# A change to a kernel

A Trainium2 kernel in raw Bass. Each change is traced through the code before it is run; then its result is given, and at the end why.

## The inputs

From the reference program:

~~~python
D_MODEL = 1024
BATCH = 1
SEQ = 512
DEPTH = 1
SSD_EXPAND = 2
D_INNER = SSD_EXPAND * D_MODEL
SSD_HEAD_DIM = 64
SSD_HEADS = D_INNER // SSD_HEAD_DIM
SSD_GROUPS = 8
SSD_STATE = 128
SSD_CONV = 5
SSD_CHUNK = 128
CONV_DIM = D_INNER + 2 * SSD_GROUPS * SSD_STATE
ATTN_HEAD_DIM = 64
ATTN_Q_HEADS = D_MODEL // ATTN_HEAD_DIM
ATTN_KV_HEADS = 4
ATTN_WIDTH = ATTN_Q_HEADS * ATTN_HEAD_DIM
KV_WIDTH = ATTN_KV_HEADS * ATTN_HEAD_DIM
WINDOW = 128
BLOCK = 128
N_BUCKETS = 32
MAX_DISTANCE = 128
D_FF = 4 * D_MODEL
EPS = 1e-6
IN_SPLITS = (D_INNER, CONV_DIM, 2 * SSD_HEADS, ATTN_WIDTH, KV_WIDTH, KV_WIDTH, 2 * D_MODEL)
N_IN = sum(IN_SPLITS)
DEPTH_2 = 2
N_A_LAYERS = DEPTH_2 // 2
N_B_LAYERS = DEPTH_2 - N_A_LAYERS
CHUNK = 128
A_WIDTH = 2 * D_MODEL
A_GROUPS = 8
A_GROUP_CH = A_WIDTH // A_GROUPS
HEAD_DIM = 64
N_Q_HEADS = D_MODEL // HEAD_DIM
N_KV_HEADS = 4
Q_PER_KV = N_Q_HEADS // N_KV_HEADS
B_WIDTH = N_Q_HEADS * HEAD_DIM
KV_WIDTH_2 = N_KV_HEADS * HEAD_DIM
def setup_inputs(seed=0):
    out = dict(first_inputs(seed))
    for name, value in second_inputs(seed + 1).items():
        if name != "x":
            out[name + "_2"] = value
    return out
def setup_inputs(seed=0):
    import zlib
    import numpy as np
    out = dict(_drawn_inputs(seed))
    spreads = {}
    factors = {'attn_sink': 8.0, 'a_ln_g_2': 3.626, 'a_ln_b_2': 8.0}
    for name, (base, spread) in spreads.items():
        noise = np.random.default_rng([zlib.crc32(name.encode()), seed]).standard_normal(out[name].shape)
        drawn = base * np.exp(spread * noise) if base else spread * noise
        out[name] = __import__('jax').numpy.asarray(drawn.astype(out[name].dtype))
    for name, factor in factors.items():
        out[name] = (out[name] * factor).astype(out[name].dtype)
    return out
~~~

## The kernel

This version passes the check below. Parts that the changes do not touch are left out, as marked.

~~~python
from contextlib import ExitStack
import math
import numpy as np
import concourse.bass as bass
from concourse import mybir
F32 = mybir.dt.float32
FR = mybir.dt.float32r
ALU = mybir.AluOpType
ACT = mybir.ActivationFunctionType
AX = mybir.AxisListType
P = 128
TOK = 512
NT = TOK // P
# ... lines 14 to 17 left out
G = 8
R = 4
HP = 64
GW = R * HP
NH = G * R
# ... lines 23 to 29 left out
PC = {}
# ... lines 31 to 34 left out
    PC[_name] = _n
    _n += _w
NPAR = _n
C_ID, C_U, C_L, C_SLOPE = 0, 128, 256, 384
NCONST = 400
class Chain:
    def __init__(self, eng, sem):
        self.eng, self.sem, self.n, self.i, self.n0, self.per = eng, sem, 0, None, 0, 0
# ... lines 43 to 47 left out
    def count(self, ins):
        self.n += 1
        ins.then_inc(self.sem, 1)
# ... lines 51 to 54 left out
        self.i, self.per, self.n0 = i, per, self.n
# ... lines 56 to 58 left out
def two_blocks(nc, d, out):
    ctx = ExitStack()
    with ctx:
        map_start = (nc.sbuf_base + 31) // 32 * 32
        def at(name, offset, shape, dt=F32):
            return nc.alloc_sbuf_tensor_at(name, shape, dt, offset=map_start + offset)
        def sem(name):
            return ctx.enter_context(nc.semaphore(name))
        KB = 1024
        A0, B0, W0, RAW0, X0, R0, C0 = 0, 32 * KB, 96 * KB, 128 * KB, 144 * KB, 160 * KB, 198 * KB
# ... lines 69 to 75 left out
        par = at("par", C0 + 1600, [P, NPAR])
# ... lines 77 to 79 left out
        cs_sb = at("cs_sb", c_at + 1 * KB, [P, NT, 64])
        e_cs = at("e_cs", c_at + 2 * KB, [P, NT, 64])
        e_st = at("e_st", c_at + 3 * KB, [P, NT, 64])
        dec = at("dec", c_at + 4 * KB, [P, 2, 2, NH])
        small = at("small", c_at + 4 * KB + 512, [P, 80])
        ssq = at("ssq", c_at + 5 * KB - 192, [P, NT * G])
        assert c_at + 5 * KB - 192 + 128 <= 212863
        ident = const[:, C_ID:C_ID + P]
        mask_u = const[:, C_U:C_U + P]
        mask_l = const[:, C_L:C_L + P]
        def col(name, i, n=1):
            return par[:, PC[name] + i:PC[name] + i + n]
        xn0 = at("xn0", B0, [P, NT, DM])
        junk0 = at("junk0", B0 + 16 * KB, [P, DM])
        wdt_raw = at("wdt_raw", B0 + 20 * KB, [P, KT, 64])
# ... lines 95 to 101 stand in the diff
        ones = at("ones", B0 + 41 * KB, [P, P])
        dt_t = at("dt_t", B0 + 42 * KB, [64, TOK])
        y_all = at("y_all", X0, [P, NT, DI])
        x_tok = at("x_tok", B0, [P, NT, GW])
# ... lines 106 to 109 left out
        dmat = [at(f"dmat{h}", B0 + (20 + 4 * h) * KB, [P, 2, TOK]) for h in range(R)]
# ... lines 111 to 114 left out
        u_raw = at("u_raw", R0 + 16 * KB, [P, 4, TOK])
        u_acc = at("u_acc", R0 + 24 * KB, [P, 4, TOK])
        e_buf = [at("e_buf0", R0 + 32 * KB, [P, TOK]), at("e_buf1", R0 + 34 * KB, [P, TOK])]
# ... lines 118 to 153 left out
        wsT = at("wsT", R0 + 32 * KB, [P, G, P])
        junk2 = at("junk2", B0, [P, DI])
        ws_cur = at("ws_cur", R0 + 36 * KB, [P, 2, P])
        class Spare:
            def __init__(self, name, hi, lo):
                self.tiles_hi = [at(f"{name}_hi{k}", o, [P, NCOL], FR) for k, o in enumerate(hi)]
                self.tiles_lo = [at(f"{name}_lo{k}", o, [P, NCOL], FR) for k, o in enumerate(lo)]
# ... lines 161 to 163 left out
                return self.tiles_lo[k][:, :] if k < len(self.tiles_lo) else w_lo[:, k, :]
        NSP = 6
        spare1 = Spare("spare1", [B0 + (16 + 2 * k) * KB for k in range(KT)], [B0 + (48 + 2 * k) * KB for k in range(NSP)])
        spare2 = Spare("spare2", [B0 + 2 * k * KB for k in range(KT)], [B0 + o * KB for o in (34, 36, 38, 42, 44, 46)])
# ... lines 168 to 174 stand in the diff
        lo_done = sem("lo_done")
        step_done = sem("step_done")
        bank_full = sem("bank_full")
        bank_free = sem("bank_free")
        def one_up(count):
            return count + 1
        def load_quarter(eng, p, q):
            if isinstance(p, int):
                src = d["w_stream"][p, q]
            else:
                src = d["w_stream"][bass.ds(p, 1), q].rearrange("o p n -> p (o n)")
            eng.dma_start(raw[:, 2 * q:2 * q + 2, :].rearrange("p k n -> p (k n)"), src) \
               .then_inc(raw_landed[q], 16)
        def make_hi(eng, p, k, first=False):
# ... lines 189 to 192 left out
            eng.activation(w_hi[:, k, :], raw[:, k, :], ACT.Copy).then_inc(hi_done, 1)
        def make_lo(eng, p, k):
            eng.wait_ge(hi_done, p * 8 + k + 1)
            eng.tensor_tensor(w_lo[:, k, :], raw[:, k, :], w_hi[:, k, :].bitcast(F32),
                              ALU.subtract).then_inc(lo_done, 1)
        def spare_hi(eng, spare, p, k):
            if k % 2 == 0:
                eng.wait_ge(raw_landed[k // 2], (p + 1) * 16)
            eng.activation(spare.hi(k), raw[:, k, :], ACT.Copy).then_inc(hi_done, 1)
        def spare_lo(eng, spare, p, k):
# ... lines 203 to 205 left out
            eng.tensor_tensor(spare.lo(k), raw[:, k, :], spare.hi(k).bitcast(F32), ALU.subtract).then_inc(lo_done, 1)
        def next_hi(eng, p, k):
# ... lines 208 to 210 left out
            eng.activation(w_hi[:, k, :], raw[:, k, :], ACT.Copy).then_inc(hi_done, 1)
        def main_step(eng, p, k, act_hi, act_lo, feature_major, og, first=True, last=True, free_wait=True,
                      before=None, after=None):
            eng.wait_ge(lo_done, p * 8 + k + 1)
            for m in range(4):
                if first and k == 0 and free_wait:
                    eng.wait_ge(bank_free, (og - 1) * 4 + m + 1)
# ... lines 218 to 233 left out
        def part_step(eng, p, k, act_hi, act_lo, feature_major, og, part, first=True, last=True, spare=None):
# ... lines 235 to 239 left out
            for m in range(4) if feature_major else part:
                if first and k == 0 and not (feature_major and part[0]):
                    eng.wait_ge(bank_free, (og - 1) * 4 + m + 1)
# ... lines 243 to 249 left out
                for n, (lhs, rhs) in enumerate(passes):
                    mm = eng.matmul(out, lhs, rhs, start=(first and k == 0 and n == 0), stop=(last and k == KT - 1 and n == 2))
# ... lines 252 to 254 left out
                elif last and k == KT - 1 and (end or not feature_major):
# ... lines 256 to 260 left out
                eng.wait_ge(step_done, p * 8 + 8)
        x_landed = [sem(f"x_landed{m}") for m in range(NT)]
        par_landed, const_landed, wdt_landed = sem("par_landed"), sem("const_landed"), sem("wdt_landed")
        rel_landed = sem("rel_landed")
# ... lines 265 to 271 stand in the diff
            def __init__(self, name, src, outs, tiles=KT, src_col=0, banks=(0, 1)):
                self.src, self.outs, self.tiles, self.src_col, self.banks = src, outs, tiles, src_col, banks
                self.turned, self.hi, self.ready = sem(name + "_turned"), sem(name + "_hi"), sem(name + "_ready")
            def pe(self, eng, ks=None, norm=None):
                for k in ks if ks is not None else range(self.tiles):
# ... lines 277 to 279 left out
                    for m in range(NT):
# ... lines 281 to 283 left out
                        t = eng.transpose(b[:, m * P:m * P + P], self.src[:, m, c:c + P], ident)
                    t.then_inc(self.turned, 1)
            def act(self, eng, ks=None):
                for k in ks if ks is not None else range(self.tiles):
                    eng.wait_ge(self.turned, k + 1)
                    for gain, hi, lo in self.outs:
                        eng.activation(hi(k), ab[self.banks[k % 2]][:, :], ACT.Copy, scale=gain(k)).then_inc(self.hi, 1)
            def dve(self, eng, ks=None):
                for k in ks if ks is not None else range(self.tiles):
                    eng.wait_ge(self.hi, (k + 1) * len(self.outs))
                    for gain, hi, lo in self.outs:
                        eng.scalar_tensor_tensor(lo(k), ab[self.banks[k % 2]][:, :], gain(k), hi(k).bitcast(F32),
                                                 ALU.mult, ALU.subtract).then_inc(self.ready, 1)
        HALVES = ((0, 1), (2, 3))
        class HalfOperand:
# ... lines 299 to 303 left out
            def at(self, i):
                return i % KT, slice(i // KT * 2 * P, i // KT * 2 * P + 2 * P)
# ... lines 306 to 314 left out
            def act(self, eng, i):
                k, t = self.at(i)
                eng.wait_ge(self.turned, i + 1)
                for gain, hi, lo in self.outs:
                    eng.activation(hi(k)[:, t], self.bank(i)[:, 0:2 * P], ACT.Copy, scale=gain(k)).then_inc(self.hi, 1)
            def dve(self, eng, i):
                k, t = self.at(i)
                eng.wait_ge(self.hi, (i + 1) * len(self.outs))
                for gain, hi, lo in self.outs:
                    eng.scalar_tensor_tensor(lo(k)[:, t], self.bank(i)[:, 0:2 * P], gain(k), hi(k)[:, t].bitcast(F32),
                                             ALU.mult, ALU.subtract).then_inc(self.ready, 1)
# ... lines 326 to 330 left out
        class RowNorm:
# ... lines 332 to 361 left out
            def pool(self, eng):
                eng.wait_ge(norm_ms, self.i + 1)
                v = small[:, self.s:self.s + NT]
                eng.tensor_tensor(v, v, minus_half.broadcast_to((P, NT)), ALU.pow).then_inc(norm_rs, 1)
# ... lines 366 to 374 left out
        class Residual:
# ... lines 376 to 379 left out
            def dve_take(self, eng, n, add=False, og=None, p=None, ms=range(NT)):
                og = self.og + n if og is None else og
                p = self.p + (n + 1) * self.np - 1 if p is None else p
                for m in ms:
                    wait_full(eng, p, og, m)
                    f = fb[:, m, n * NCOL:(n + 1) * NCOL]
                    if add:
                        eng.tensor_tensor(f, f, mb[m][:, :], ALU.add).then_inc(bank_free, 1)
                    else:
                        eng.tensor_copy(f, mb[m][:, :]).then_inc(bank_free, 1)
            def act_sq(self, eng, n, og=None, ms=range(NT)):
                og = self.og + n if og is None else og
                for m in ms:
                    i = n * NT + m
                    eng.wait_ge(bank_free, og * 4 + m + 1)
# ... lines 395 to 418 left out
        def row_bcast(ap, off, n):
            return bass.AP(ap.tensor, off, [[0, P], [1, n]])
        norm0 = RowNorm(0, xn0, junk0, 4)
        op0 = NormOperand("op0", xn0, [to_a(lambda k: col("pre_mix", k))])
# ... lines 423 to 444 stand in the diff
            return v.unsqueeze(3).broadcast_to((P, cn, R, HP))
        NORMED = G - 2
        def norm_group(eng, g):
            y = y_all[:, :, g * GW:(g + 1) * GW]
            f = ssq[:, g * NT:(g + 1) * NT].unsqueeze(2).broadcast_to((P, NT, GW))
# ... lines 450 to 457 stand in the diff
            b = ab[2 + bank]
            for c in range(NT):
                cs = slice(c * P, c * P + P)
                if part == 1:
                    x = eng.matmul(b[:, cs], u_acc[:, 2, cs], c_st[:, cs], start=True, stop=True)
# ... lines 463 to 477 stand in the diff
                    x = eng.matmul(ab[c // 2][:, (c % 2) * GW + r * HP:(c % 2) * GW + r * HP + HP],
# ... lines 479 to 485 stand in the diff
            eng.wait_ge(aux_free[bank], g * 5 + (3, 4, 4)[i])
            for n in (2 * i, 2 * i + 1):
                c, dr = OFF[n]
                h = c - 1 if dr == 0 else 2 - c
                x = eng.matmul(ab[2 + bank][:, (n % 2) * GW:(n % 2) * GW + GW], c_st[:, c * P:c * P + P], hst[:, h, dr, :],
                               start=True, stop=True)
            x.then_inc(off_full, 1)
# ... lines 493 to 497 left out
        class Attention:
# ... lines 499 to 506 left out
            def act_take_kv(self, eng, p, og):
                for m in range(4):
                    wait_full(eng, p, og, m)
                    dst = kt_sb[:, m, :] if m < 2 else vt_sb[:, m - 2, :]
                    eng.activation(dst, mb[m][:, :], ACT.Copy).then_inc(bank_free, 1)
            def pe_turn_v(self, eng, og):
                for j in range(2):
                    eng.wait_ge(bank_free, og * 4 + 3 + j)
# ... lines 515 to 517 left out
            def act_v(self, eng):
                for j in range(2):
                    eng.wait_ge(v_turned, self.b + j + 1)
                    eng.activation(v_sb[:, :, j * P:j * P + P], ab[j][:, :].rearrange("p (c n) -> p c n", c=NT),
                                   ACT.Copy).then_inc(v_in, 1)
            def act_take_k(self, eng, j):
                eng.wait_ge(logits, one_up(j * 32 + self.b * 32))
                for half in range(2):
                    rows = slice(half * HP, half * HP + HP)
                    for to in (half, 1 - half):
                        eng.activation(self.k_hh[half][to * HP:to * HP + HP, :],
                                       kt_sb[rows, bass.ds(j, 1), :].rearrange("p o n -> p (o n)"), ACT.Copy).then_inc(k_hi, 1)
            def dve_take_k(self, eng, j):
                for half in range(2):
                    rows = slice(half * HP, half * HP + HP)
                    eng.wait_ge(k_hi, j * 4 + (self.b * 4 + 2 * half + 2))
                    for to in (half, 1 - half):
                        eng.tensor_tensor(self.k_ll[half][to * HP:to * HP + HP, :], kt_sb[rows, bass.ds(j, 1), :].rearrange("p o n -> p (o n)"),
                                          self.k_hh[half][rows, :].bitcast(F32), ALU.subtract).then_inc(k_lo, 1)
            def act_take_q(self, eng, j, p, og):
                for m in range(4):
                    wait_full(eng, p, og, m)
                    for half in range(2):
                        rows = slice(half * HP, half * HP + HP)
                        eng.activation(self.q_hl[half][rows, m, :], mb[m][rows, :], ACT.Copy, scale=0.125).then_inc(q_hi, 1)
            def dve_take_q(self, eng, j):
                for m in range(4):
# ... lines 545 to 549 left out
                    lo.then_inc(bank_free, 1)
            def pe_logits(self, eng, j, t, c, og):
                half, r = t // 4, t % 4
                if t < 4 and c == 0:
                    eng.wait_ge(bank_free, og * 4 + (t + 1))
# ... lines 555 to 612 left out
            def act_exp(self, eng, j, t, cs):
# ... lines 614 to 620 left out
                for c in cs:
                    eng.activation(pr[t % 2][:, c, 0:self.w], lg[t % 2][:, c, 0:self.w], ACT.Exp,
                                   bias=small[:, ng + c:ng + c + 1],
                                   accum_out=small[:, sm + c:sm + c + 1]).then_inc(exp_done, 1)
                if NT - 1 in cs:
                    eng.activation(small[:, 44 + 4 * (t % 2):48 + 4 * (t % 2)], small[:, ng:ng + NT], ACT.Exp,
                                   bias=self.sink_col(j, t)).then_inc(sink_exp, 1)
# ... lines 628 to 718 left out
        def dve_turn(dve, ch, res, norm, op, **take):
# ... lines 720 to 722 left out
            def scale(m):
# ... lines 724 to 820 left out
        def _(pool):
# ... lines 822 to 833 left out
            def ssd_pool(gp, half):
                g = gp * 2 + half
                for dr in range(2):
                    pool.wait_ge(xdt_done, g * 2 + dr + 1)
                    pool.tensor_tensor(xw[:, dr].rearrange("p c (r q) -> p c r q", r=R), xdt[:, dr].rearrange("p c (r q) -> p c r q", r=R),
                                       per_head(e_st, 0, NT, dr, g), ALU.mult).then_inc(xw_done, 1)
# ... lines 840 to 854 left out
            pool.tensor_tensor(f, f, minus_half.broadcast_to((P, NORMED * NT)), ALU.pow).then_inc(y_rs, 1)
# ... lines 856 to 860 left out
            pool.tensor_tensor(f, f, minus_half.broadcast_to((P, (G - NORMED) * NT)), ALU.pow).then_inc(y_rs, 1)
# ... lines 862 to 871 left out
            pool.tensor_tensor(v, v, minus_half.broadcast_to((P, NT)), ALU.pow).then_inc(v_rs, 1)
# ... lines 873 to 882 left out
        def _(act):
# ... lines 884 to 887 left out
            def load(dst, src, signal):
                act.dma_start(dst, src).then_inc(signal, 16)
# ... lines 890 to 900 left out
            act.activation(wdt_hi[:, :, :], wdt_raw[:, :, :], ACT.Copy).then_inc(dt_w_hi, 1)
# ... lines 902 to 904 left out
            act.wait_ge(dt_pe, 1)
            act.activation(dt_t[:, :], ab[2][0:64, :], ACT.Copy).then_inc(dt_act, 1)
            act.wait_ge(dt_dve, 1)
            act.activation(sp_t[2][:, :, :], sp_t[1][:, :, :], ACT.Exp, scale=-1.0).then_inc(dt_act, 1)
            act.activation(sp_t[7][:, 0, :], col("a_log", 0, 64), ACT.Exp).then_inc(dt_act, 1)
            hi(1, range(0, 5))
            act.wait_ge(dt_pe, 3)
            act.activation(cs_sb[:, :, :].rearrange("p c h -> p (c h)"), ab[1][:, 0:256], ACT.Copy).then_inc(dt_act, 1)
            act.wait_ge(dt_act, 4)
            act.activation(e_cs[:, :, :], cs_sb[:, :, :], ACT.Exp).then_inc(dt_act, 1)
            tot = ab[0][:, 0:256].rearrange("p (c h) -> p c h", h=64)
            for step in range(2):
                for dr in range(2):
                    c = 1 + step if dr == 0 else 2 - step
                    act.activation(dec[:, step, dr, :], tot[:, c, dr * NH:(dr + 1) * NH], ACT.Exp).then_inc(dt_act, 1)
# ... lines 920 to 927 stand in the diff
            def take_x(p):
# ... lines 929 to 934 stand in the diff
                act.activation(c_st[:, :] if m == 3 else u_acc[:, m, :], u_acc[:, m, :], ACT.Silu).then_inc(silu_done, 1)
            def take_turned(g, part):
                act.wait_ge(turned, g * 4 + part + 1)
                if part == 0:
                    act.activation(b_tok[:, :, :].rearrange("p c n -> p (c n)"), ab[2][:, :], ACT.Copy).then_inc(aux_free[0], 1)
                else:
                    t = part - 2
# ... lines 942 to 960 stand in the diff
                def slots(a, b):
                    for s in range(a, b):
                        q = half * 12 + s
# ... lines 964 to 988 stand in the diff
                        act.activation(sz[:, m, :], mb[m][:, :], ACT.Silu).then_inc(bank_free, 1)
                slots(7, 8)
                if not last:
                    silu(g + 1, 0)
                    act.wait_ge(off_full, g * 3 + 3)
                    silu(g + 1, 1)
# ... lines 995 to 1005 stand in the diff
                act.wait_ge(gated, g + 1)
                for c in range(NT):
                    if c:
                        act.wait_ge(y_sq, g * 4 + c)
                    act.activation(sq_t[:, :], y_group(g)[:, c, :], ACT.Square,
                                   accum_out=ssq[:, bass.ds(g * NT + c, 1)]).then_inc(y_sq, 1)
            with act.Fori(0, 3) as gp:
                ssd_act(gp, 0)
                ssd_act(gp, 1)
            ssd_act(3, 0)
            ssd_act(3, 1)
            op_y.act(act, [0, 1])
            for k in range(14):
                hi(P_SSD + 1 + k // 8, [k % 8])
                op_y.act(act, [k + 2])
            hi(P_SSD + 2, [6, 7])
            hi(P_SSD + 3, [0, 1])
# ... lines 1023 to 1025 left out
            with act.Fori(0, 2) as j:
                act.wait_ge(step_done, 8 * P_QG)
                act.wait_ge(biased, one_up(j * 32))
                act.wait_ge(rel_stored, 16)
                act.dma_start(bias8[:, :, :], rel_bias(j)).then_inc(bias_landed, 16)
                act.wait_ge(bank_free, j * 8 + 4 * O_QG)
# ... lines 1032 to 1038 left out
                for m in range(4):
                    act.wait_ge(bank_free, j * 8 + (4 * (O_QG + 1) + m + 1))
                    act.activation(gt[:, m, :], gt[:, m, :], ACT.Tanh, scale=0.5).then_inc(g_tanh, 1)
            for n in range(2):
                if n == 0:
                    act.wait_ge(bank_free, 4 * O_GA)
                    load_bgate(2)
                    hi(P_GA + 1)
                if n == 0:
                    act.wait_ge(bank_free, 4 * (O_GA + 1))
# ... lines 1049 to 1055 left out
                for m in range(4):
                    act.wait_ge(bank_free, 4 * (O_GA + n) + m + 1)
                    c = slice(n * NCOL, (n + 1) * NCOL)
                    act.activation(ga[:, m, c], ga[:, m, c], ACT.Tanh, scale=0.5).then_inc(ga_tanh, 1)
# ... lines 1060 to 1070 left out
            for h in range(2):
                base, ob = P_MLP + 8 * h, O_MLP + 6 * h
                hi(base + 1, range(7) if h else [6])
                with act.Fori(0, 4) as i:
                    for m in range(4):
                        wait_full(act, i + base, i + ob, m)
                        act.wait_ge(f_ready, one_up(i * 4 + 16 * h))
                        act.activation(relu[:, m, :], mb[m][:, :], ACT.Relu).then_inc(bank_free, 1)
                    make_hi(act, i + (base + 1), 7)
                    for m in range(4):
                        act.wait_ge(f_sq, i * 4 + (16 * h + m + 1))
                        act.activation(f_hi[:, bass.ds(i * 4 + m, 1), :].rearrange("p o t -> p (o t)"), relu[:, m, :], ACT.Copy).then_inc(f_act, 1)
# ... lines 1083 to 1099 left out
            for n in range(4):
                for m in range(4):
                    wait_full(act, P_V + n, O_V + n, m)
                    act.activation(vv[:, m, n * NCOL:(n + 1) * NCOL], mb[m][:, :], ACT.Gelu_apprx_tanh,
                                   accum_out=small[:, 64 + n * 4 + m:65 + n * 4 + m]).then_inc(bank_free, 1)
# ... lines 1105 to 1151 left out
            with act.Fori(0, 2) as j:
# ... lines 1153 to 1158 left out
                for m in range(4):
                    act.wait_ge(bank_free, j * 8 + (4 * (O_QZ + 1) + m + 1))
                    act.wait_ge(z_gate, one_up(j * 4))
                    act.activation(gt[:, m, :], mix[:, m, bass.ds(j * NCOL, NCOL)], ACT.Tanh, scale=0.5).then_inc(z_tanh, 1)
# ... lines 1163 to 1169 left out
        def _(pe):
            def panel(p, og, operand, feature_major, ready=None, first=True, last=True, free_wait=True, aux=None, k_off=0):
                for k in range(KT):
# ... lines 1173 to 1175 left out
                    main_step(pe, p, k, h, l, feature_major, og, first, last, free_wait)
# ... lines 1177 to 1206 left out
            x.then_inc(dt_pe, 1)
            def dt_under(k):
                if k == 0:
                    pe.wait_ge(dt_act, 1)
                    for c in range(NT):
                        x = pe.transpose(ab[3][:, c * 64:c * 64 + 64], dt_t[:, c * P:c * P + P], ident[0:64, 0:64])
                    x.then_inc(dt_pe, 1)
                elif k == 5:
                    pe.wait_ge(dt_dve, 2)
                    for c in range(NT):
                        pe.matmul(ab[1][:, c * 64:c * 64 + NH], mask_u, sp_t[5][:, c, 0:NH], start=True, stop=True)
                        pe.matmul(ab[1][:, c * 64 + NH:c * 64 + 64], mask_l, sp_t[5][:, c, NH:64], start=True, stop=True)
                    pe.wait_ge(ones_set, 2)
                    pe.matmul(ab[0][:, 0:256], ones[:, :], sp_t[5][:, :, :].rearrange("p c h -> p (c h)"), start=True, stop=True).then_inc(dt_pe, 1)
                elif k == 7:
                    pe.wait_ge(dt_act, 4)
                    for c in range(NT):
                        x = pe.transpose(ab[2][0:64, c * P:c * P + P], cs_sb[:, c, :], ident)
                    x.then_inc(dt_pe, 1)
                    pe.wait_ge(rel_landed, 32)
# ... lines 1227 to 1242 stand in the diff
                last = isinstance(gp, int) and half == 1
                for s in range(12):
                    q = half * 12 + s
                    p = gp * 3 + (P_Z + q // 8)
# ... lines 1247 to 1258 stand in the diff
            ssd_pe(3, 0)
            ssd_pe(3, 1)
            def fo(k):
                return f_hi[:, k, :], f_lo[:, k, :]
# ... lines 1263 to 1265 left out
            pe.wait_ge(gated, G)
# ... lines 1267 to 1376 left out
        def _(dve):
# ... lines 1378 to 1383 left out
            bias = par[:, PC["dt_bias"]:PC["dt_bias"] + 64].unsqueeze(1).broadcast_to((P, NT, 64))
            dve.wait_ge(dt_pe, 2)
            ch(dve.tensor_tensor(t[0], ab[3][:, 0:256].rearrange("p (c h) -> p c h", h=64), bias, ALU.add))
            dve.scalar_tensor_tensor(t[1], t[0], -1.0, t[0], ALU.mult, ALU.max).then_inc(dt_dve, 1)
            dve.wait_ge(dt_act, 3)
# ... lines 1389 to 1396 left out
            ch(dve.tensor_scalar(t[4], t[4], 2.0, None, ALU.mult))
            ch(dve.scalar_tensor_tensor(dt_sb[:, :, :], t[0], 0.0, t[4], ALU.max, ALU.add))
            a_row = sp_t[7][:, 0, :].unsqueeze(1).broadcast_to((P, NT, 64))
# ... lines 1400 to 1407 stand in the diff
                def tap(m, k):
# ... lines 1409 to 1417 stand in the diff
                    for m in two:
                        ch.wait(0 if k == 4 and m == two[1] else 1)
                        acc = u_acc[:, m, o0:o1_]
                        ins = dve.scalar_tensor_tensor(acc, u_raw[:, m, i0:i0 + o1_ - o0], tap(m, k), acc, ALU.mult, ALU.add)
                        if k == 4:
                            ins.then_inc(conv_done, 1)
                        else:
                            ch.count(ins)
            def mask_cb(g):
                dve.wait_ge(turned, g * 4 + 2)
                for dr, mask in enumerate((mask_u, mask_l)):
                    i = dve.tensor_tensor(cb_m[:, dr, :].rearrange("p (c l) -> p c l", c=NT), ab[3][:, :].rearrange("p (c l) -> p c l", c=NT),
                                          mask.unsqueeze(1).broadcast_to((P, NT, P)), ALU.mult)
                    if dr:
# ... lines 1432 to 1450 stand in the diff
                def take_states(i):
                    dve.wait_ge(states_full, g * 3 + (i + 1))
                    bank = ab[2 + i % 2]
                    h = hst[:, i]
                    if i == 0:
                        dve.tensor_copy(h.rearrange("p a n -> p (a n)"), bank[:, :]).then_inc(aux_free[0], 1)
                        dve.wait_ge(aux_free[0], g * 5 + 3)
                        return
                    dd = dec[:, i - 1, :, bass.ds(g * R, R)].unsqueeze(3).broadcast_to((P, 2, R, HP))
                    ch(dve.tensor_tensor(h.rearrange("p a (r q) -> p a r q", r=R), hst[:, i - 1].rearrange("p a (r q) -> p a r q", r=R), dd, ALU.mult))
                    h = h.rearrange("p a n -> p (a n)")
                    dve.tensor_tensor(h, h, bank[:, :], ALU.add).then_inc(aux_free[i % 2], 1)
                    dve.wait_ge(aux_free[i % 2], g * 5 + (3 + i // 2))
                def take_off(i):
                    bank = (i + 1) % 2
                    dve.wait_ge(off_full, g * 3 + (i + 1))
                    for n in (2 * i, 2 * i + 1):
                        c, dr = OFF[n]
                        b = ab[2 + bank][:, (n % 2) * GW:(n % 2) * GW + GW].rearrange("p (r q) -> p r q", r=R)
                        ec = e_cs[:, c, bass.ds(g * R + dr * NH, R)].unsqueeze(2).broadcast_to((P, R, HP))
                        ins = dve.tensor_tensor(off_t[:, n % 2, :].rearrange("p (r q) -> p r q", r=R), b, ec, ALU.mult)
                        if n % 2:
                            ins.then_inc(aux_free[bank], 1)
                            dve.wait_ge(aux_free[bank], g * 5 + (4, 5, 5)[i])
# ... lines 1475 to 1479 left out
                        y = y_group(g)[:, OFF[n][0], :]
                        ch(dve.tensor_tensor(y, y, off_t[:, n % 2, :], ALU.add))
                dve.wait_ge(aux_free[0], g * 5 + 2)
                dve.wait_ge(aux_free[1], g * 5 + 2)
# ... lines 1484 to 1506 stand in the diff
                    y2 = y_group(g)[:, 2 * t2:2 * t2 + 2, :]
                    ch(dve.tensor_tensor(y2, y2, ab[t2][:, :].rearrange("p (c n) -> p c n", c=2), ALU.add))
                dve.wait_ge(bank_free, gp * 12 + (4 * O_Z + 4))
# ... lines 1510 to 1516 stand in the diff
                ssd_group(gp, 1)
                ch.leave(3)
            def group_ms(g0, g1):
                dve.wait_ge(y_sq, 4 * g1)
# ... lines 1521 to 1525 left out
            group_ms(NORMED, G)
# ... lines 1527 to 1529 left out
            for g in range(NORMED, G):
                norm_group(dve, g)
            op_y.dve(dve, range(4, 16))
            for n in range(2):
                for m in range(NT):
                    wait_full(dve, P_SSD + 2 * n + 1, O_SSD + n, m)
                    dve.tensor_copy(mix[:, m, n * NCOL:(n + 1) * NCOL], mb[m][:, :]).then_inc(bank_free, 1)
            dve.wait_ge(bank_free, 4 * (O_SSD + 2))
# ... lines 1538 to 1541 left out
            with dve.Fori(0, 2) as j:
# ... lines 1543 to 1548 left out
                for m in range(NT):
                    wait_full(dve, j * 2 + (P_QG + 1), j * 2 + (O_QG + 1), m)
                    dve.tensor_tensor(gt[:, m, :], mb[m][:, :], bgate[:, :], ALU.add).then_inc(bank_free, 1)
# ... lines 1552 to 1558 left out
            for n in range(2):
                dve.wait_ge(bg_landed, 16 * (3 + n))
                for m in range(NT):
                    wait_full(dve, P_GA + n, O_GA + n, m)
                    dve.tensor_tensor(ga[:, m, n * NCOL:(n + 1) * NCOL], mb[m][:, :], bgate[:, :], ALU.add).then_inc(bank_free, 1)
                if n == 0:
                    op_o1.dve(dve)
            for n in range(2):
                for m in range(NT):
# ... lines 1568 to 1572 left out
                    dve.scalar_tensor_tensor(gt[:, m, :], ga[:, m, c], 1.0, mb[m][:, :], ALU.add, ALU.mult).then_inc(bank_free, 1)
                    dve.wait_ge(bank_free, 4 * (O_AO + n) + m + 1)
# ... lines 1575 to 1580 left out
            for h in range(2):
                base, ob = P_MLP + 8 * h, O_MLP + 6 * h
                with dve.Fori(0, 4) as i:
                    for m in range(4):
                        dve.wait_ge(bank_free, i * 4 + (4 * ob + m + 1))
                        dve.tensor_tensor(relu[:, m, :], relu[:, m, :], relu[:, m, :], ALU.mult).then_inc(f_sq, 1)
                    for m in range(4):
                        dve.wait_ge(f_act, i * 4 + (16 * h + m + 1))
                        tile = bass.ds(i * 4 + m, 1)
                        dve.tensor_tensor(f_lo[:, tile, :].rearrange("p o t -> p (o t)"), relu[:, m, :],
                                          f_hi[:, tile, :].rearrange("p o t -> p (o t)").bitcast(F32), ALU.subtract).then_inc(f_ready, 1)
# ... lines 1592 to 1595 left out
            dve.wait_ge(bank_free, 4 * (O_V + 4))
# ... lines 1597 to 1606 left out
            for m in range(NT):
                row = vv[:, m, :]
# ... lines 1609 to 1687 left out
    def add(m, rows=0):
# ... lines 1689 to 1740 left out
def packed_params(w):
    par = np.zeros((P, NPAR), np.float32)
# ... lines 1743 to 1777 left out
~~~

## The check

Each version is built for the chip and then run in the instruction-level simulator with its race detector on. The run must end, and the outputs must be finite and agree with the reference within bounds. A version can fail by a data race, a semaphore race, a deadlock, NaN or inf, wrong values, a read of memory that it has not written, or a refusal by the build. The simulator fills memory that was never written with NaN and refuses most reads of bytes that still belong to an earlier tile.

## Change 1, to the kernel above

~~~diff
--- before.py
+++ after.py
@@ -95,7 +95,9 @@
         wdt_hi = at("wdt_hi", B0 + 22 * KB, [P, KT, 64], FR)
         wdt_lo = at("wdt_lo", B0 + 24 * KB, [P, KT, 64], FR)
         sp_t = [at(f"sp_t{i}", B0 + (26 + i) * KB, [P, NT, 64]) for i in range(8)]
-        cst_sb = at("cst_sb", B0 + 60 * KB, [64, TOK])
+        cs_hl = at("cs_hl", B0 + 60 * KB, [P, TOK], FR)
+        pick = at("pick", B0 + 63 * KB, [P, 64])
+        picked = at("picked", B0 + 63 * KB + 256, [P, 2, 2, R], FR)
         rel_lhs = at("rel_lhs", B0 + 36 * KB, [33, NQ])
         rel_hot = at("rel_hot", B0 + 37 * KB, [33, TOK])
         rel_row = at("rel_row", B0 + 58 * KB, [NQ, TOK])
@@ -168,7 +170,6 @@
         spare3 = Spare("spare3", [B0 + o * KB for o in (36, 38, 44, 46, 52, 54, 60, 62)], [R0 + (26 + 2 * k) * KB for k in range(NSP)])
         mb = [ctx.enter_context(nc.psum_tensor(f"main{m}", [P, 512], F32)) for m in range(4)]
         ab = [ctx.enter_context(nc.psum_tensor(f"aux{m}", [P, 512], F32)) for m in range(4)]
-        cs_dram = nc.dram_tensor("cs_rows", (2, G, R, TOK), F32, kind="Internal").ap()
         rel_dram = nc.dram_tensor("rel_rows", (NQ, P * TOK), F32, kind="Internal").ap()
         raw_landed = [sem(f"raw_landed{q}") for q in range(4)]
         hi_done = sem("hi_done")
@@ -265,7 +266,7 @@
         dt_w_hi, dt_w_lo = sem("dt_w_hi"), sem("dt_w_lo")
         dt_act, dt_dve, dt_pe = sem("dt_act"), sem("dt_dve"), sem("dt_pe")
         ones_set = sem("ones_set")
-        cs_stored, rel_stored = sem("cs_stored"), sem("rel_stored")
+        rel_stored = sem("rel_stored")
         rel_pe, rel_dve = sem("rel_pe"), sem("rel_dve")
         dve_chain, act_chain = sem("dve_chain"), sem("act_chain")
         class NormOperand:
@@ -423,22 +424,15 @@
         conv_done, silu_done = sem("conv_done"), sem("silu_done")
         turned = sem("turned")
         aux_free = [sem("aux2_free"), sem("aux3_free")]
-        decay_landed = [sem(f"decay_landed{h}") for h in range(R)]
         xdt_done, xw_done, skip_done = sem("xdt_done"), sem("xw_done"), sem("skip_done")
         arg_done, decay_done, t_done = sem("arg_done"), sem("decay_done"), sem("t_done")
+        centred, arg_full, arg_in, pick_set = sem("centred"), sem("arg_full"), sem("arg_in"), sem("pick_set")
         states_full = sem("states_full")
         y_full, off_full, gated = sem("y_full"), sem("off_full"), sem("gated")
         y_sq, y_ms, y_rs, y_normed = sem("y_sq"), sem("y_ms"), sem("y_rs"), sem("y_normed")
         op_y = NormOperand("op_y", y_all, [(lambda k: col("ssd_norm", k), lambda k: f_hi[:, k, :], lambda k: f_lo[:, k, :])], tiles=16)
         TILES = [2, 3, 0, 1]
         OFF = [(0, 1), (3, 0), (1, 0), (1, 1), (2, 0), (2, 1)]
-        def load_decay(eng, g, r):
-            if isinstance(g, int):
-                src = bass.AP(cs_dram.tensor, (g * R + r) * TOK, [[0, P], [NH * TOK, 2], [1, TOK]])
-            else:
-                row = cs_dram[:, bass.ds(g, 1), r, :]
-                src = bass.AP(row.tensor, row.offset, [[0, P], [NH * TOK, 2], [1, TOK]])
-            eng.dma_start(dmat[r][:, :, :], src).then_inc(decay_landed[r], 16)
         def per_head(arr, c0, cn, dr, g):
             v = arr[:, c0:c0 + cn, dr * NH:dr * NH + NH]
             v = v[:, :, bass.ds(g * R, R)]
@@ -450,8 +444,19 @@
             eng.tensor_tensor(y, y, f, ALU.mult).then_inc(y_normed, 1)
         def y_group(g):
             return y_all[:, :, bass.ds(g * GW, GW)]
-        def pe_turn(eng, g, part):
+        def pe_arg(eng, g, r, half):
+            if r == 0:
+                eng.wait_ge(pick_set, g + 1)
+            if not (isinstance(g, int) and g == 0 and r == 0):
+                for b in range(2):
+                    eng.wait_ge(aux_free[b], g * 5 + r)
+            for dr in range(2):
+                one_row = picked[:, half, dr, r:r + 1].broadcast_to((P, P))
+                x = eng.matmul(ab[2 + dr][:, :], one_row, cs_hl[:, :], start=True, stop=True)
+            x.then_inc(arg_full, 1)
+        def pe_turn(eng, g, part, half):
             bank = part % 2
+            eng.wait_ge(arg_done, g * 4 + (part // 2 + 1))
             if not (isinstance(g, int) and g == 0 and part < 2):
                 eng.wait_ge(aux_free[bank], g * 5 + part // 2)
             eng.wait_ge(silu_done, g * 4 + part + 1)
@@ -463,15 +468,16 @@
                 else:
                     x = eng.transpose(b[:, cs], u_acc[:, (2, None, 0, 1)[part], cs], ident)
             x.then_inc(turned, 1)
-        def pe_states(eng, g, i):
+        def pe_states(eng, g, i, half):
             if i == 0:
                 eng.wait_ge(xw_done, g * 2 + 2)
+            eng.wait_ge(arg_done, g * 4 + (3 + i // 2))
             eng.wait_ge(aux_free[i % 2], g * 5 + (2 + i // 2))
             for dr in range(2):
                 c = i if dr == 0 else 3 - i
                 x = eng.matmul(ab[2 + i % 2][:, dr * GW:(dr + 1) * GW], b_tok[:, c, :], xw[:, dr, c, :], start=True, stop=True)
             x.then_inc(states_full, 1)
-        def pe_y(eng, g, r):
+        def pe_y(eng, g, r, half):
             eng.wait_ge(t_done, g * 4 + r + 1)
             for c in range(NT):
                 for dr in range(2):
@@ -479,7 +485,7 @@
                                    dmat[r][:, dr, c * P:c * P + P], xdt[:, dr, c, r * HP:r * HP + HP],
                                    start=(dr == 0), stop=(dr == 1))
             x.then_inc(y_full, 1)
-        def pe_off(eng, g, i):
+        def pe_off(eng, g, i, half):
             bank = (i + 1) % 2
             if i == 0:
                 eng.wait_ge(aux_free[0], g * 5 + 4)
@@ -920,8 +926,8 @@
             hi(1, range(5, KT))
             act.wait_ge(dt_dve, 3)
             act.activation(e_st[:, :, :], sp_t[6][:, :, :], ACT.Exp).then_inc(dt_act, 1)
-            act.wait_ge(dt_dve, 4)
-            act.dma_start(cs_dram.rearrange("a g r t -> (a g r) t"), cst_sb[:, :]).then_inc(cs_stored, 16)
+            act.wait_ge(dt_pe, 4)
+            act.activation(cs_hl[0:64, :], ab[2][0:64, :], ACT.Copy).then_inc(dt_act, 1)
             act.wait_ge(rel_dve, 1)
             act.dma_start(rel_dram.rearrange("h (i t) -> h i t", t=TOK),
                           rel_row[:, :].unsqueeze(1).broadcast_to((NQ, P, TOK))).then_inc(rel_stored, 16)
@@ -929,6 +935,23 @@
                 for m in range(4):
                     wait_full(act, p, p, m)
                     act.activation(u_raw[:, m, :], mb[m][:, :], ACT.Copy).then_inc(bank_free, 1)
+            def centre(g, taken, pair):
+                two = TILES[2 * pair:2 * pair + 2]
+                act.wait_ge(bank_free, taken + (max(two) + 1))
+                for m in two:
+                    act.activation(u_acc[:, m, :], u_raw[:, m, :], ACT.Identity, bias=par[:, bass.ds(g * 4 + (PC["conv_b"] + m), 1)],
+                                   scale=par[:, bass.ds(g * 20 + (PC["conv_w"] + m * 5 + 2), 1)]).then_inc(centred, 1)
+            def take_arg(g, r):
+                act.wait_ge(arg_full, g * 4 + (r + 1))
+                if not (isinstance(g, int) and g == 0 and r < 2):
+                    act.wait_ge(t_done, g * 4 + (r - 1))
+                for c in range(NT):
+                    cs = slice(c * P, c * P + P)
+                    x = act.activation(e_buf[r % 2][:, cs], ab[2][:, cs], ACT.Identity, bias=cs_sb[:, c, bass.ds(g * R + r, 1)])
+                x.then_inc(arg_in, 1)
+            def decay_exp(g, r):
+                act.wait_ge(arg_done, g * 4 + (r + 1))
+                act.activation(e_buf[r % 2][:, :], e_buf[r % 2][:, :], ACT.Exp).then_inc(decay_done, 1)
             def silu(g, n):
                 m = TILES[n]
                 act.wait_ge(conv_done, g * 4 + n + 1)
@@ -942,19 +965,22 @@
                     act.wait_ge(skip_done, g)
                     act.activation(x_tok[:, :, t * P:(t + 1) * P], ab[2 + t][:, :].rearrange("p (c n) -> p c n", c=NT), ACT.Copy).then_inc(aux_free[t], 1)
             take_x(0)
+            centre(0, 0, 0)
+            centre(0, 0, 1)
             hi(2, range(0, 3))
             for n in range(4):
                 silu(0, n)
             hi(2, range(3, 6))
-            act.wait_ge(cs_stored, 16)
-            for r in range(R):
-                load_decay(act, 0, r)
+            take_arg(0, 0)
             take_turned(0, 0)
+            take_arg(0, 1)
             hi(2, range(6, 7))
             take_turned(0, 2)
             take_turned(0, 3)
             take_x(1)
             hi(2, [7])
+            decay_exp(0, 0)
+            decay_exp(0, 1)
             def ssd_act(gp, half):
                 g = gp * 2 + half
                 last = isinstance(gp, int) and half == 1
@@ -964,25 +990,27 @@
                         if isinstance(gp, int) and q >= 16:
                             break
                         make_hi(act, gp * 3 + (P_Z + 1 + q // 8), q % 8)
-                def decay_exp(r):
-                    act.wait_ge(arg_done, g * 4 + r + 1)
-                    act.activation(e_buf[r % 2][:, :], e_buf[r % 2][:, :], ACT.Exp).then_inc(decay_done, 1)
-                decay_exp(0)
-                decay_exp(1)
-                slots(0, 4 - half)
+                slots(0, 2)
+                take_arg(g, 2)
+                slots(2, 3)
+                decay_exp(g, 2)
+                slots(3, 4 - half)
                 if half == 1:
                     if last:
                         att1.act_take_kv(act, P_KV, O_KV)
                     else:
                         take_x(gp * 3 + (P_Z + 1))
                     slots(3, 4)
-                decay_exp(2)
-                decay_exp(3)
-                slots(4, 7)
+                taken = gp * 12 + (4, 12)[half]
                 if not last:
-                    for r in range(R):
-                        act.wait_ge(y_full, g * 4 + (r + 1))
-                        load_decay(act, g + 1, r)
+                    centre(g + 1, taken, 0)
+                slots(4, 5)
+                take_arg(g, 3)
+                slots(5, 6)
+                decay_exp(g, 3)
+                if not last:
+                    centre(g + 1, taken, 1)
+                slots(6, 7)
                 if half == 0:
                     for m in range(4):
                         wait_full(act, gp * 3 + P_Z, gp * 3 + O_Z, m)
@@ -995,11 +1023,15 @@
                     slots(8, 9)
                     silu(g + 1, 2)
                     silu(g + 1, 3)
+                    take_arg(g + 1, 0)
                     slots(9, 10)
                     take_turned(g + 1, 0)
                     slots(10, 11)
+                    take_arg(g + 1, 1)
                     if half == 1:
                         take_x(gp * 3 + (P_Z + 2))
+                    decay_exp(g + 1, 0)
+                    decay_exp(g + 1, 1)
                     slots(11, 12)
                     take_turned(g + 1, 2)
                     take_turned(g + 1, 3)
@@ -1227,16 +1259,19 @@
                     pe.matmul(ab[3][0:NQ, :], rel_lhs[:, :], rel_hot[:, :], start=True, stop=True).then_inc(rel_pe, 1)
             panel(0, 0, ao, True, free_wait=False, aux=dt_under)
             def turn_first(k):
+                if k == 3:
+                    pe.wait_ge(dt_dve, 6)
+                    pe.wait_ge(rel_dve, 1)
+                    pe.wait_ge(dt_act, 11)
+                    pe_arg(pe, 0, 0, 0)
                 if k == 4:
-                    pe.wait_ge(dt_dve, 4)
-                    pe.wait_ge(rel_dve, 1)
-                    pe.wait_ge(dt_act, 10)
-                    pe_turn(pe, 0, 0)
-                    pe_turn(pe, 0, 1)
+                    pe_turn(pe, 0, 0, 0)
+                    pe_turn(pe, 0, 1, 0)
                 if k == 5:
-                    pe_turn(pe, 0, 2)
+                    pe_arg(pe, 0, 1, 0)
                 if k == 6:
-                    pe_turn(pe, 0, 3)
+                    pe_turn(pe, 0, 2, 0)
+                    pe_turn(pe, 0, 3, 0)
             panel(1, 1, ao, True, aux=turn_first)
             def ssd_pe(gp, half):
                 g = gp * 2 + half
@@ -1247,12 +1282,13 @@
                     if not (isinstance(gp, int) and q >= 16):
                         h, l = ao(q % 8)
                         main_step(pe, p, q % 8, h, l, q >= 8, p)
-                    for f, i in {2: ((pe_states, 0), (pe_states, 1)), 3: ((pe_y, 0),), 4: ((pe_y, 1), (pe_states, 2)), 5: ((pe_y, 2),),
-                                 6: ((pe_y, 3), (pe_off, 0)), 7: ((pe_off, 1), (pe_off, 2))}.get(s, ()):
-                        f(pe, g, i)
+                    for f, i in {1: ((pe_arg, 2),), 2: ((pe_states, 0), (pe_states, 1)), 3: ((pe_y, 0),), 4: ((pe_y, 1), (pe_arg, 3)),
+                                 5: ((pe_states, 2), (pe_y, 2)), 6: ((pe_y, 3), (pe_off, 0)), 7: ((pe_off, 1), (pe_off, 2))}.get(s, ()):
+                        f(pe, g, i, half)
                     if not last:
-                        for i in {9: (0, 1), 11: (2, 3)}.get(s, ()):
-                            pe_turn(pe, g + 1, i)
+                        for f, i in {8: ((pe_arg, 0),), 9: ((pe_turn, 0), (pe_turn, 1)), 10: ((pe_arg, 1),),
+                                     11: ((pe_turn, 2), (pe_turn, 3))}.get(s, ()):
+                            f(pe, g + 1, i, 1 - half)
             with pe.Fori(0, 3) as gp:
                 ssd_pe(gp, 0)
                 ssd_pe(gp, 1)
@@ -1400,8 +1436,14 @@
             dve.scalar_tensor_tensor(t[5], dt_sb[:, :, :], -1.0, a_row, ALU.mult, ALU.mult).then_inc(dt_dve, 1)
             dve.wait_ge(dt_act, 9)
             dve.tensor_tensor(t[6], ab[0][:, 0:256].rearrange("p (c h) -> p c h", h=64), cs_sb[:, :, :], ALU.subtract).then_inc(dt_dve, 1)
-            dve.wait_ge(dt_pe, 4)
-            dve.tensor_copy(cst_sb[:, :], ab[2][0:64, :]).then_inc(dt_dve, 1)
+            dve.tensor_tensor(pick[:, :], ident[:, 0:64], ident[:, 64:P], ALU.add).then_inc(dt_dve, 1)
+            dve.wait_ge(dt_dve, 4)
+            def pick_rows(g, half):
+                dve.tensor_copy(picked[:, half], pick[:, :].rearrange("p (a h) -> p a h", a=2)[:, :, bass.ds(g * R, R)]).then_inc(pick_set, 1)
+            pick_rows(0, 0)
+            dve.wait_ge(dt_act, 11)
+            dve.tensor_tensor(cs_hl[64:P, :], ab[2][0:64, :], cs_hl[0:64, :].bitcast(F32), ALU.subtract).then_inc(dt_dve, 1)
+            dve.tensor_scalar(cs_sb[:, :, :], cs_sb[:, :, :], -1.0, None, ALU.mult).then_inc(dt_dve, 1)
             dve.wait_ge(rel_pe, 1)
             dve.tensor_copy(rel_row[:, :], ab[3][0:NQ, :]).then_inc(rel_dve, 1)
             def conv(g, taken, pair):
@@ -1409,9 +1451,7 @@
                     return par[:, bass.ds(g * 20 + (PC["conv_w"] + m * 5 + k), 1)]
                 two = TILES[2 * pair:2 * pair + 2]
                 dve.wait_ge(bank_free, taken + (max(two) + 1))
-                for m in two:
-                    ch.count(dve.tensor_scalar(u_acc[:, m, :], u_raw[:, m, :], tap(m, 2), par[:, bass.ds(g * 4 + (PC["conv_b"] + m), 1)],
-                                               ALU.mult, ALU.add))
+                dve.wait_ge(centred, g * 4 + (2 * pair + 2))
                 for k in (0, 1, 3, 4):
                     s = k - 2
                     o0, o1_, i0 = max(0, -s), TOK - max(0, s), max(0, s)
@@ -1432,19 +1472,21 @@
                         i.then_inc(aux_free[1], 1)
                     else:
                         ch(i)
+            def arg_min(g, r):
+                dve.wait_ge(arg_in, g * 4 + (r + 1))
+                for c in range(NT):
+                    e = e_buf[r % 2][:, c * P:c * P + P]
+                    x = dve.scalar_tensor_tensor(e, ab[3][:, c * P:c * P + P], cs_sb[:, c, bass.ds(g * R + (NH + r), 1)], e,
+                                                 ALU.add, ALU.min)
+                x.then_inc(arg_done, 1)
             conv(0, 0, 0)
+            arg_min(0, 0)
             conv(0, 0, 1)
             mask_cb(0)
+            arg_min(0, 1)
             def ssd_group(gp, half):
                 g = gp * 2 + half
                 last = isinstance(gp, int) and half == 1
-                def decay(r):
-                    dm = dmat[r][:, :, :].rearrange("p a (c l) -> p a c l", c=NT)
-                    dve.wait_ge(decay_landed[r], g * 16 + 16)
-                    for dr in range(2):
-                        cs = cs_sb[:, :, bass.ds(g * R + (dr * NH + r), 1)].broadcast_to((P, NT, P))
-                        ch(dve.tensor_tensor(dm[:, dr], dm[:, dr], cs, ALU.subtract))
-                    dve.tensor_tensor(e_buf[r % 2][:, :], dmat[r][:, 0, :], dmat[r][:, 1, :], ALU.min).then_inc(arg_done, 1)
                 def weigh(r):
                     dve.wait_ge(decay_done, g * 4 + r + 1)
                     dve.tensor_tensor(dmat[r][:, :, :], cb_m[:, :, :], e_buf[r % 2][:, :].unsqueeze(1).broadcast_to((P, 2, TOK)), ALU.mult).then_inc(t_done, 1)
@@ -1484,23 +1526,24 @@
                 for dr in range(2):
                     dve.tensor_tensor(xdt[:, dr].rearrange("p c (r q) -> p c r q", r=R), x_tok[:, :, :].rearrange("p c (r q) -> p c r q", r=R),
                                       per_head(dt_sb, 0, NT, dr, g), ALU.mult).then_inc(xdt_done, 1)
-                decay(0)
-                decay(1)
                 weigh(0)
+                if not last:
+                    pick_rows(g + 1, 1 - half)
+                arg_min(g, 2)
                 weigh(1)
-                decay(2)
-                decay(3)
                 take_states(0)
                 take_states(1)
+                arg_min(g, 3)
                 weigh(2)
+                take_states(2)
                 weigh(3)
-                take_states(2)
                 if not last:
                     conv(g + 1, gp * 12 + (4, 12)[half], 0)
                 for i in range(3):
                     take_off(i)
                 if not last:
                     conv(g + 1, gp * 12 + (4, 12)[half], 1)
+                    arg_min(g + 1, 0)
                 for t2 in range(2):
                     if t2 == 0:
                         dve.wait_ge(y_full, g * 4 + 4)
@@ -1510,7 +1553,8 @@
                 dve.tensor_tensor(y_group(g), y_group(g), sz[:, :, half * GW:(half + 1) * GW], ALU.mult).then_inc(gated, 1)
                 if not last:
                     mask_cb(g + 1)
-            per = len(TILES) * 4 + 1 + 2 * R + 2 + 3 + 6 + 2
+                    arg_min(g + 1, 1)
+            per = len(TILES) * 3 + 1 + 2 + 3 + 6 + 2
             with dve.Fori(0, 3) as gp:
                 ch.enter(gp, 2 * per)
                 ssd_group(gp, 0)
~~~

### Trace

1. Inventory, in diff order.
- `cst_sb` goes. `cs_hl` (2 KB at B0+60 KB), `pick` (256 B at B0+63 KB) and `picked` (64 B after it) arrive.
- `cs_dram`, `cs_stored`, `load_decay` and `decay_landed` go. `centred`, `arg_full`, `arg_in` and `pick_set` arrive.
- `pe_arg` writes `ab[2]` and `ab[3]`. `pe_turn` and `pe_states` gain `arg_done` waits.
- ACT: `cs_hl` high half (dt_act 11), `centre`, `take_arg`, `decay_exp` moved out, new order in prelude and group.
- PE: `turn_first` and the slot table are reordered.
- DVE: `pick`, `pick_rows`, low half of `cs_hl`, in-place negation of `cs_sb`, `conv` without its centre tap, `arg_min`, new group order, `per` changed.

2. Does the matmul rebuild the row? `pick[k,h]` is 1 at k=h and k=64+h, so a column of `picked` sums `cs_hl[h]` (high) and `cs_hl[64+h]` (low). `ab[2]` gets direction 0 and `ab[3]` direction 1. With `cs_sb` negated, `take_arg` makes row minus column, and `arg_min` does the same for direction 1 and takes the minimum. This matches the removed `decay`. `arg_min` has one PSUM tensor input, which is legal.

3. Setup counts. `dt_act`: 1 dt_t, 2 exp, 3 a_log, 4 cs_sb, 5 e_cs, 6 to 9 dec, 10 e_st, 11 `cs_hl`. `dt_dve`: 1 t[1], 2 t[5], 3 t[6], 4 pick, 5 low half, 6 negation. PE waits for 6 and 11 before `pe_arg(0,0)`. Is the old `cs_sb` still needed when it is negated? DVE waits for dt_act 11, past the `e_cs` Exp and the PE transpose (dt_pe 4), and its t[6] subtraction is covered by dt_dve 4. That closes. The same wait keeps ACT and DVE from reading bank `ab[2]` together.

4. `picked` has two halves. `pick_rows(g+1, 1-half)` overwrites the half of g-1, whose last matmul was followed by `arg_full`, `arg_in` and DVE's own `arg_min(g-1,3)`. `pick_set` reaches g+2 for group g+1, as `pe_arg` asks. Closed.

5. Removed waits: `load_decay` held `y_full` before rewriting `dmat[r]`. Now `weigh(0)` of g+1 writes it. DVE's `dve.wait_ge(y_full, g * 4 + 4)` comes earlier on the same queue, so the reads are finished. Closed there.

6. Banks. `pe_arg(g,r)` waits for both `aux_free` at 5g+r: for r=2 both x copies are out, and for r=3 states 0 and 1 are out. Turns 0/1 wait for arg_done 4g+1, turns 2/3 for 4g+2, states 0/1 for 4g+3, states 2 for 4g+4. `pe_off` follows states 2 on PE. For g=3, r=3 the thresholds are aux_free 18 and arg_done 16. No bank is left with two users.

7. Chain count: `conv` now counts taps 0, 1 and 3 for two tiles, 6 per pair and 12 per group, equal to `len(TILES) * 3`. The decay's 2R counts are gone from `per` too. `centred` stands at 4(g+1)+2 and +4 when `conv(g+1)` needs it, and `centre` writes `u_acc` only after ACT has waited for turned 4g+4.

8. Queue order inside the loop. ACT at the end of a group: silu(g+1, 0..3), then `take_arg(g+1, 0)`. DVE: `conv(g+1,…,0)`, take_off, `conv(g+1,…,1)`, then `arg_min(g+1, 0)`. Both convs precede `arg_min`, so silu 2 and 3 can get conv_done before ACT must supply `arg_in`. Middle trip g=2: silu(3,3) needs conv_done 16, given by the second conv of g=3, ahead of `arg_min(3,0)`. No cycle. Last group g=7: `last` is true and all next-group calls are skipped.

9. Does the prelude keep that order? On DVE:
`conv(0, 0, 0)`, `arg_min(0, 0)`, `conv(0, 0, 1)`, `mask_cb(0)`, `arg_min(0, 1)`.
On ACT: `take_x(0)`, both `centre` calls, `hi(2, range(0, 3))`, `for n in range(4): silu(0, n)`, `hi(2, range(3, 6))`, `take_arg(0, 0)`.
The order differs from the loop's.

10. Running it by hand: `centre` raises `centred` to 4. DVE's first conv handles TILES[0:2] = 2, 3 and its k=4 taps raise conv_done to 2. DVE then enters `arg_min(0, 0)`, whose first line is `dve.wait_ge(arg_in, g * 4 + (r + 1))`, that is arg_in >= 1.

11. ACT runs silu(0,0) (conv_done >= 1) and silu(0,1) (>= 2). silu(0,2) executes `act.wait_ge(conv_done, g * 4 + n + 1)` with value 3. The third increment comes only from `conv(0, 0, 1)`, behind DVE's `arg_min(0, 0)`.

12. Can anything else raise `arg_in`? Its only increment is `x.then_inc(arg_in, 1)` in `take_arg`, which runs on ACT; the first call stands after all four silus. Can another engine raise `conv_done`? Only the k=4 branch of `conv` on DVE does. As each engine's waits block its own instruction stream, ACT waits for conv_done 3 and DVE for arg_in 1, each produced behind the other's wait. PE may already have filled `ab[2]` and `ab[3]` (`arg_full` 1), which helps neither. The left-out lines lie outside both sequences.

13. Weighing. The arithmetic, bank handover, double buffer and loop order hold up where printed. The prelude cycle depends on no timing and occurs on every schedule before the first group. Hidden placements near B0+60 KB and the step-0 stationary operand are lesser uncertainties. The forecast is a hang, with DVE in the first `arg_min` and ACT in silu(0,2).

Verdict before the run: it deadlocks (chance of passing: 3 in 100).

### Result

The version deadlocked.

~~~text
DeadlockException: Deadlock detected!
simulate(): machine quiescent with 13 timeline(s) still parked — deadlock:
  Core 0: DVE waits for ACT, ACT waits for DVE.
  The program has branches, so an instruction said to be still to come may never run.
  Core 0: DVE is stuck at I-12503 (TensorScalarPtr, kernel.py:1479): arg_in (Sem153) is 0 and must be >= 1. ACT I-1013 (Activation, kernel.py:950) would add 1, but comes 9 instructions after I-999, where ACT is stuck; 15 more instructions would add to it.
  Core 0: ACT is stuck at I-999 (Activation, kernel.py:958): conv_done (Sem140) is 2 and must be >= 3. DVE I-12522 (TensorScalarPtr, kernel.py:1461) would add 1, but comes 11 instructions after
~~~

## Trying a fix

Step 11 found it: the message has DVE in `arg_min(0, 0)` with `arg_in` at 0 of 1, and ACT before `silu(0, 2)` with `conv_done` at 2 of 3. The repair must issue `take_arg(0, 0)` before that silu.

~~~diff
--- before.py
+++ after.py
@@ -969,8 +969,10 @@
             centre(0, 0, 1)
             hi(2, range(0, 3))
-            for n in range(4):
-                silu(0, n)
+            silu(0, 0)
+            silu(0, 1)
+            take_arg(0, 0)
+            silu(0, 2)
+            silu(0, 3)
             hi(2, range(3, 6))
-            take_arg(0, 0)
             take_turned(0, 0)
             take_arg(0, 1)
~~~

`take_arg(0, 0)` needs only `arg_full` 1, which PE gives at k=3, so DVE can reach `conv(0, 0, 1)`. Moving only `arg_min` would likely leave PE's k=4 turn waiting for `arg_done` behind ACT's `hi(2, range(3, 6))`; this order avoids that. No count changes. The remaining risks are faults that the hang hid: a left-out tile sharing bytes with `cs_hl` or `picked`, and the step-0 matmul operand. Chance of passing: 82 in 100.

The patched version failed with a data race.

~~~text
RaceCondition: Single-core race (core 0)
WRITE(f_lo_138) without proper synchronization with prior op READ(rel_row_82) that updates rel_stored to 16, but this WRITE only waited on rel_stored >= 0. The prior op is SDMA packets on HWDGE queue of Activation (qActDynamicHW) engines 0,1,2,3,4,5,6,7,8,9,10,11,12,13,14,15 (#9 on engine 0).
Prior Instruction I-971 : ACT DMACopy wait:S[rel_dve]>=1 out=[dt.float32@rel_rows_set:[[512, 2048], [1, 1], [1, 512]]] in=[dt.float32@rel_row_82_set:[[512, 16], [0, 128], [1, 512]]] queue=qActDynamicHW mode=Copy oob_is_err=True cce_op=AluOpType.bypass single_packet=False ant_dge_precooked=False  update:S[rel_stored]+=16
[cut]
~~~

### A second try, on top of the first

The first fault is gone; a race that the hang hid now shows. ACT's I-971 reads `rel_row` and adds 16 to `rel_stored`, but the write to `f_lo` over those bytes is not ordered after it. The writer's own lines are cut from the message; it is likely DVE's `op_y.dve`. Before the change, `load_decay` sent DMAs on the same ACT queue after I-971. Within one ring a later write follows an earlier read, and DVE waited for `decay_landed`, so it inherited that order. Deleting the loads removed it; the printed wait for `rel_stored` stands only in the later attention loop. ACT has to wait for 16 where it waited for `cs_stored`, before `take_turned(0, 0)`: its `aux_free` increment carries the order to DVE and PE, and `xdt_done` carries it to Pool.

~~~diff
--- before.py
+++ after.py
@@ -975,4 +975,5 @@
             silu(0, 3)
             hi(2, range(3, 6))
+            act.wait_ge(rel_stored, 16)
             take_turned(0, 0)
             take_arg(0, 1)
~~~

ACT issued the store earlier on its own stream, after `rel_dve`, so the wait cannot close a cycle. DVE's `aux_free[0]` wait in group 0 then puts every later write of `f_lo` after the read of `rel_row`. The threshold is the full 16 and no count changes. What remains is another order that the deleted loads or the `y_full` waits on ACT gave silently, or a left-out alias of `cs_hl`; the printed waits suggest neither. Chance of passing: 80 in 100.

The patched version passed the check.

The run confirms the missing order behind the race and that both patches together pass; the patched version was not run on a chip. The patch cures the fault and keeps the change. It gives up overlap: ACT waits for the whole store before `take_turned(0, 0)`, though, if `op_y.dve` is the writer and no left-out tile on those bytes is written sooner, a wait before `op_y.act(act, [0, 1])` would be a later place. So "ACT has to wait for 16 where it waited for `cs_stored`" is too strong. That `op_y.dve` is the writer remains a guess.

## Why change 1 failed

The rule for the hang comes from the code and the message: each producer stands behind its own engine's blocked wait. The kernel before the change had no `arg_in`, and placed only `conv` calls before `mask_cb(0)`. Swapping `conv(0, 0, 1)` and `arg_min(0, 0)` would also open the two-engine cycle (not run), but probably leaves a second hang with PE if `make_hi`, whose waits are not printed, waits for panel 1's steps. So "must issue `take_arg(0, 0)` before that silu" in the first try holds only while the DVE prelude keeps its order.

The second fault's rule is that bytes which a DMA on ACT's queue reads may be rewritten by a compute instruction only after a wait that implies the read has ended. `load_decay`'s DMAs followed the store in the same rings and gave that order silently; a wait for the store's own semaphore replaces it.

The Trainium skill's page on debugging hangs names unsatisfiable semaphore waits as a cause of kernel hangs, so a chip would hang too (not run).

The trace in hindsight. Steps 9 to 12 decided the first run and hold: they set the two prelude orders side by side. Step 5 is incomplete: it treats only the `y_full` wait, while the change also removes the waits on `cs_stored` and `decay_landed`. The trace never asks what still orders the read of `rel_row` by the store to `rel_dram` before later writes to those bytes, and the second run failed there. Recounts agree: `dt_act` 11, `dt_dve` 6, twelve chain counts per group for `conv`, and for g=3, r=3 `aux_free` 18 and `arg_done` 16. Step 8 rightly cleared the loop, where both `conv` calls precede `arg_min(g + 1, 0)`. The patched version leaves the DVE prelude as it was and moves ACT's `take_arg(0, 0)` between the silus instead. Step 13 left placements near B0+60 KB and the step-0 operand as lesser uncertainties; the patched version passed the check with both unchanged.

To carry over. When a change adds a handshake in both directions between two engines, list the prelude's calls for each engine separately from the loop's and check that no producer stands behind a wait that needs the other engine's blocked producer. When it deletes DMAs and their waits, ask which earlier DMAs on the same queue those waits also ordered.
